# Final phase (expert-output summation, second layer norm, gated PLE addition, output store) processes the token tiles in a new order, with buffers and semaphore counts indexed by position

A Trainium2 kernel in raw Bass, reviewed for correctness before it was run.

## The reference

~~~python
import jax, jax.numpy as jnp
from jax import lax
import numpy as np
D_MODEL = 1024
BATCH = 1
SEQ = 512
DEPTH = 1
DEC_BATCH = 8
DEC_SEQ = 8
PAST_LEN = 2048
PAGE_SIZE = 128
N_HEADS = 8
HEAD_DIM = 64
ATT_WIDTH = N_HEADS * HEAD_DIM
IDX_HEADS = 4
IDX_DIM = 64
TOP_K_MAX = 256
Q_BLOCK = 128
ROPE_THETA = 10000.0
POOL_WINDOWS = (2, 4, 8, 16)
POOL_GROUPS = 4
POOL_WIDTH = 512
POOL_GW = POOL_WIDTH // POOL_GROUPS
POOL_STATE = 15
N_EXPERTS = 64
TOP_K_EXPERTS = 8
N_GROUPS = 8
TOPK_GROUPS = 4
EXPERT_DIM = 256
SHARED_DIM = 256
ROUTED_SCALE = 2.5
PLE_DIM = 256
LN_EPS = 1e-5
DN_ALPHA = (2 * DEPTH) ** 0.25
DN_BETA = (8 * DEPTH) ** -0.25
IN_SIZES = (ATT_WIDTH, HEAD_DIM, HEAD_DIM, IDX_HEADS * IDX_DIM, IDX_DIM, IDX_HEADS, POOL_WIDTH, D_MODEL, D_MODEL)
IN_WIDTH = sum(IN_SIZES)
kernel_name = 'dsa_pool_hybrid_moe_step'
def layer_norm(x, g, b):
    xf = x.astype(jnp.float32)
    mu = jnp.mean(xf, axis=-1, keepdims=True)
    var = jnp.mean(jnp.square(xf - mu), axis=-1, keepdims=True)
    return ((xf - mu) * lax.rsqrt(var + LN_EPS) * g + b).astype(x.dtype)
def rope(x, pos):
    d = x.shape[-1]
    inv = ROPE_THETA ** (-jnp.arange(0, d, 2, dtype=jnp.float32) / d)
    ang = pos.astype(jnp.float32)[:, None] * inv[None, :]
    cos = jnp.cos(ang)[:, None, :]
    sin = jnp.sin(ang)[:, None, :]
    xf = x.astype(jnp.float32)
    x1, x2 = xf[..., : d // 2], xf[..., d // 2:]
    return jnp.concatenate([x1 * cos - x2 * sin, x2 * cos + x1 * sin], axis=-1).astype(x.dtype)
def project_in(x, pos, w_in):
    B, T, _ = x.shape
    offs = np.cumsum(IN_SIZES)[:-1].tolist()
    q, k, v, qi, ki, wi, u, ga, gb = jnp.split(x @ w_in, offs, axis=-1)
    q = rope(q.reshape(B, T, N_HEADS, HEAD_DIM), pos)
    k = rope(k[:, :, None, :], pos)[:, :, 0]
    qi = rope(qi.reshape(B, T, IDX_HEADS, IDX_DIM), pos)
    ki = rope(ki[:, :, None, :], pos)[:, :, 0]
    wi = wi * IDX_HEADS ** -0.5
    return q, k, v, qi, ki, wi, u, ga, gb
def sparse_attention(q, qi, wi, q_pos, k, v, ki, top_k):
    B, T = q.shape[:2]
    L = k.shape[1]
    k_pos = jnp.arange(L, dtype=jnp.int32)
    dots = jnp.einsum('bthd,bsd->bths', qi.astype(jnp.float32), ki.astype(jnp.float32)) * IDX_DIM ** -0.5
    score = jnp.einsum('bth,bths->bts', wi.astype(jnp.float32), jax.nn.relu(dots))
    admissible = k_pos[None, :] <= q_pos[:, None]
    score = jnp.where(admissible[None], score, -jnp.inf)
    _, idx = lax.top_k(score, top_k)
    valid = idx <= q_pos[None, :, None]
    gather = jax.vmap(lambda rows, ids: rows[ids])
    k_sel = gather(k, idx).astype(jnp.float32)
    v_sel = gather(v, idx).astype(jnp.float32)
    logits = jnp.einsum('bthd,btkd->bthk', q.astype(jnp.float32), k_sel) * HEAD_DIM ** -0.5
    logits = jnp.where(valid[:, :, None, :], logits, -jnp.inf)
    p = jax.nn.softmax(logits, axis=-1)
    o = jnp.einsum('bthk,btkd->bthd', p, v_sel)
    return o.reshape(B, T, ATT_WIDTH).astype(q.dtype)
def prompt_attention(q, qi, wi, k, v, ki):
    B, T = q.shape[:2]
    nb = T // Q_BLOCK
    top_k = min(TOP_K_MAX, T // 4)
    def to_blocks(a):
        return jnp.moveaxis(a.reshape((B, nb, Q_BLOCK) + a.shape[2:]), 1, 0)
    def block(args):
        qb, qib, wib, pb = args
        return sparse_attention(qb, qib, wib, pb, k, v, ki, top_k)
    pos = jnp.arange(T, dtype=jnp.int32).reshape(nb, Q_BLOCK)
    out = lax.map(block, (to_blocks(q), to_blocks(qi), to_blocks(wi), pos))
    return jnp.moveaxis(out, 0, 1).reshape(B, T, ATT_WIDTH)
def pool_mix(u_ext, pos, w_grp, scale):
    B = u_ext.shape[0]
    P = POOL_STATE
    T = u_ext.shape[1] - P
    cs = jnp.cumsum(u_ext.astype(jnp.float32), axis=1)
    cs = jnp.concatenate([jnp.zeros_like(cs[:, :1]), cs], axis=1)
    u_new = u_ext[:, P:].astype(jnp.float32)
    outs = []
    for g, w in enumerate(POOL_WINDOWS):
        sl = slice(g * POOL_GW, (g + 1) * POOL_GW)
        win_sum = cs[:, P + 1:P + T + 1, sl] - cs[:, P + 1 - w:P + T + 1 - w, sl]
        count = jnp.minimum(pos + 1, w).astype(jnp.float32)[None, :, None]
        outs.append(win_sum / count - u_new[:, :, sl])
    r = jnp.stack(outs, axis=2)
    r = jnp.einsum('btgc,gcd->btgd', r, w_grp.astype(jnp.float32)).reshape(B, T, POOL_WIDTH)
    return (r * scale).astype(u_ext.dtype)
def merge_out(attn, pool, ga, gb, w_att_out, w_pool_out, w_out):
    return (jax.nn.sigmoid(ga) * (attn @ w_att_out) + jax.nn.sigmoid(gb) * (pool @ w_pool_out)) @ w_out
def swiglu(x, w13, w2):
    a, b = jnp.split(x @ w13, 2, axis=-1)
    return (jax.nn.silu(a) * b) @ w2
def moe(h, w_router, router_bias, w_exp13, w_exp2, w_sh13, w_sh2):
    N = h.shape[0]
    s = jax.nn.sigmoid((h @ w_router).astype(jnp.float32))
    sb = s + router_bias.astype(jnp.float32)
    grp = sb.reshape(N, N_GROUPS, N_EXPERTS // N_GROUPS)
    grp_score = jnp.sum(lax.top_k(grp, 2)[0], axis=-1)
    _, gidx = lax.top_k(grp_score, TOPK_GROUPS)
    gmask = jnp.sum(jax.nn.one_hot(gidx, N_GROUPS, dtype=jnp.float32), axis=1) > 0
    emask = jnp.repeat(gmask, N_EXPERTS // N_GROUPS, axis=1)
    _, eidx = lax.top_k(jnp.where(emask, sb, -jnp.inf), TOP_K_EXPERTS)
    gate = jnp.take_along_axis(s, eidx, axis=1)
    gate = gate / jnp.sum(gate, axis=-1, keepdims=True) * ROUTED_SCALE
    combine = jnp.einsum('nk,nke->ne', gate, jax.nn.one_hot(eidx, N_EXPERTS, dtype=jnp.float32)).astype(h.dtype)
    y = swiglu(h, w_sh13, w_sh2)
    for e in range(N_EXPERTS):
        y = y + combine[:, e:e + 1] * swiglu(h, w_exp13[e], w_exp2[e])
    return y
def setup_inputs(seed: int = 0) -> dict:
    key = jax.random.key(seed)
    keys = jax.random.split(key, 32)
    def nrm(i, shape, scale=1.0):
        return jax.random.normal(keys[i], shape, jnp.float32) * scale
    n_pages = PAST_LEN // PAGE_SIZE
    n_used = DEC_BATCH * n_pages
    n_phys = n_used + max(1, n_used // 4)
    page_table = jax.random.permutation(keys[0], n_phys)[:n_used].reshape(DEC_BATCH, n_pages).astype(jnp.int32)
    return {
        'x_prompt': nrm(1, (BATCH, SEQ, D_MODEL)),
        'x_sample': nrm(2, (DEC_BATCH, DEC_SEQ, D_MODEL)),
        'cache_k': nrm(3, (DEPTH, n_phys, PAGE_SIZE, HEAD_DIM)),
        'cache_v': nrm(4, (DEPTH, n_phys, PAGE_SIZE, HEAD_DIM)),
        'cache_kidx': nrm(5, (DEPTH, n_phys, PAGE_SIZE, IDX_DIM)),
        'state_pool': nrm(6, (DEPTH, DEC_BATCH, POOL_STATE, POOL_WIDTH)),
        'page_table': page_table,
        'p_prompt': nrm(7, (DEPTH, BATCH, SEQ, PLE_DIM)),
        'p_sample': nrm(8, (DEPTH, DEC_BATCH, DEC_SEQ, PLE_DIM)),
        'w_in': nrm(9, (DEPTH, D_MODEL, IN_WIDTH), D_MODEL ** -0.5),
        'w_att_out': nrm(10, (DEPTH, ATT_WIDTH, D_MODEL), ATT_WIDTH ** -0.5),
        'w_pool_grp': nrm(11, (DEPTH, POOL_GROUPS, POOL_GW, POOL_GW), POOL_GW ** -0.5),
        'pool_scale': 1.0 + nrm(12, (DEPTH, POOL_WIDTH), 0.05),
        'w_pool_out': nrm(13, (DEPTH, POOL_WIDTH, D_MODEL), POOL_WIDTH ** -0.5),
        'w_out': nrm(14, (DEPTH, D_MODEL, D_MODEL), D_MODEL ** -0.5 * DN_BETA),
        'ln1_g': 1.0 + nrm(15, (DEPTH, D_MODEL), 0.05),
        'ln1_b': nrm(16, (DEPTH, D_MODEL), 0.02),
        'w_router': nrm(17, (DEPTH, D_MODEL, N_EXPERTS), D_MODEL ** -0.5),
        'router_bias': nrm(18, (DEPTH, N_EXPERTS), 0.01),
        'w_exp13': nrm(19, (DEPTH, N_EXPERTS, D_MODEL, 2 * EXPERT_DIM), D_MODEL ** -0.5),
        'w_exp2': nrm(20, (DEPTH, N_EXPERTS, EXPERT_DIM, D_MODEL), EXPERT_DIM ** -0.5 * DN_BETA),
        'w_sh13': nrm(21, (DEPTH, D_MODEL, 2 * SHARED_DIM), D_MODEL ** -0.5),
        'w_sh2': nrm(22, (DEPTH, SHARED_DIM, D_MODEL), SHARED_DIM ** -0.5 * DN_BETA),
        'ln2_g': 1.0 + nrm(23, (DEPTH, D_MODEL), 0.05),
        'ln2_b': nrm(24, (DEPTH, D_MODEL), 0.02),
        'w_ple_in': nrm(25, (DEPTH, PLE_DIM, D_MODEL), PLE_DIM ** -0.5),
        'w_ple_gate': nrm(26, (DEPTH, D_MODEL, D_MODEL), D_MODEL ** -0.5),
    }
def reference(x_prompt, x_sample, cache_k, cache_v, cache_kidx, state_pool, page_table, p_prompt, p_sample,
              w_in, w_att_out, w_pool_grp, pool_scale, w_pool_out, w_out, ln1_g, ln1_b,
              w_router, router_bias, w_exp13, w_exp2, w_sh13, w_sh2, ln2_g, ln2_b, w_ple_in, w_ple_gate):
    B, S, D = x_prompt.shape
    DB, T, _ = x_sample.shape
    past = page_table.shape[1] * cache_k.shape[2]
    pos_p = jnp.arange(S, dtype=jnp.int32)
    pos_s = past + jnp.arange(T, dtype=jnp.int32)
    top_k_s = min(TOP_K_MAX, (past + T) // 4)
    xp, xs = x_prompt, x_sample
    kp_l, vp_l, kip_l, pp_l, ks_l, vs_l, kis_l, ps_l = [], [], [], [], [], [], [], []
    for i in range(DEPTH):
        q, k, v, qi, ki, wi, u, ga, gb = project_in(xp, pos_p, w_in[i])
        attn_p = prompt_attention(q, qi, wi, k, v, ki)
        u_ext = jnp.concatenate([jnp.zeros((B, POOL_STATE, POOL_WIDTH), u.dtype), u], axis=1)
        pool_p = pool_mix(u_ext, pos_p, w_pool_grp[i], pool_scale[i])
        mix_p = merge_out(attn_p, pool_p, ga, gb, w_att_out[i], w_pool_out[i], w_out[i])
        kp_l.append(k); vp_l.append(v); kip_l.append(ki); pp_l.append(u_ext[:, -POOL_STATE:])
        qs, ks, vs, qis, kis, wis, us, gas, gbs = project_in(xs, pos_s, w_in[i])
        k_all = jnp.concatenate([cache_k[i][page_table].reshape(DB, past, HEAD_DIM), ks], axis=1)
        v_all = jnp.concatenate([cache_v[i][page_table].reshape(DB, past, HEAD_DIM), vs], axis=1)
        ki_all = jnp.concatenate([cache_kidx[i][page_table].reshape(DB, past, IDX_DIM), kis], axis=1)
        attn_s = sparse_attention(qs, qis, wis, pos_s, k_all, v_all, ki_all, top_k_s)
        us_ext = jnp.concatenate([state_pool[i].astype(us.dtype), us], axis=1)
        pool_s = pool_mix(us_ext, pos_s, w_pool_grp[i], pool_scale[i])
        mix_s = merge_out(attn_s, pool_s, gas, gbs, w_att_out[i], w_pool_out[i], w_out[i])
        ks_l.append(ks); vs_l.append(vs); kis_l.append(kis); ps_l.append(us_ext[:, -POOL_STATE:])
        h = jnp.concatenate([(DN_ALPHA * xp + mix_p).reshape(B * S, D), (DN_ALPHA * xs + mix_s).reshape(DB * T, D)], axis=0)
        h = layer_norm(h, ln1_g[i], ln1_b[i])
        h = layer_norm(DN_ALPHA * h + moe(h, w_router[i], router_bias[i], w_exp13[i], w_exp2[i], w_sh13[i], w_sh2[i]), ln2_g[i], ln2_b[i])
        pe = jnp.concatenate([p_prompt[i].reshape(B * S, PLE_DIM), p_sample[i].reshape(DB * T, PLE_DIM)], axis=0).astype(h.dtype)
        h = h + jax.nn.sigmoid(h @ w_ple_gate[i]) * (pe @ w_ple_in[i])
        xp = h[:B * S].reshape(B, S, D)
        xs = h[B * S:].reshape(DB, T, D)
    return (xp, xs, jnp.stack(kp_l), jnp.stack(vp_l), jnp.stack(kip_l), jnp.stack(pp_l),
            jnp.stack(ks_l), jnp.stack(vs_l), jnp.stack(kis_l), jnp.stack(ps_l))
_drawn_inputs = setup_inputs
def setup_inputs(seed=0):
    import zlib
    import numpy as np
    out = dict(_drawn_inputs(seed))
    spreads = {}
    factors = {'ln2_b': 3.171}
    for name, (base, spread) in spreads.items():
        noise = np.random.default_rng([zlib.crc32(name.encode()), seed]).standard_normal(out[name].shape)
        drawn = base * np.exp(spread * noise) if base else spread * noise
        out[name] = __import__('jax').numpy.asarray(drawn.astype(out[name].dtype))
    for name, factor in factors.items():
        out[name] = (out[name] * factor).astype(out[name].dtype)
    return out
~~~

## The kernel before

This version passed the check below.

Parts that the change does not touch are left out, as marked.

~~~python
from contextlib import ExitStack
import concourse.bass as bass
from concourse import mybir
P = 128
D = 1024
KT = D // P
SEQ = 512
DB = 8
DT = 8
NS = DB * DT
NTOK = SEQ + NS
PAST = 2048
PAGE = 128
NPG = PAST // PAGE
SK = PAST + DT
H = 8
HD = 64
IH = 4
IDX = 64
PW = 512
PG = 4
PST = 15
NE = 64
TOPE = 8
ED = 256
PLE = 256
TOP_P = 128
TOP_S = 256
ALPHA = 2 ** 0.25
EPS = 1e-5
SCALE_ROUTED = 2.5
CAP = 128
BIG = 8192.0
STRUCK = -3.4e38
BARRED = -3.0e38
STRUCK_TEST = -3.3e38
MASKED = -1e30
F32 = mybir.dt.float32
BF16 = mybir.dt.bfloat16
I32 = mybir.dt.int32
U32 = mybir.dt.uint32
ALU = mybir.AluOpType
ACT = mybir.ActivationFunctionType
AX = mybir.AxisListType.X
ROWS = [128, 128, 128, 128, 64]
NT = len(ROWS)
KEYS = [128 * (t + 1) for t in range(4)]
SP_OFF = [0, 128, 384, 768]
QC, KVC, UC, GAC, GBC = 0, 512, 964, 1476, 2500
KVW = UC - KVC
CONSTS = {}
_at = 0
for _name, _w in (("ident", 128), ("upper", 128), ("ones", 128), ("iota", 128), ("hmask", 4), ("selT", 32),
                  ("icount", 64), ("newmask", 8), ("tokid", 5), ("gid", 32), ("sel", 256), ("rep", 512), ("mhalf", 1), ("blocks", 4)):
    CONSTS[_name] = (_at, _w)
    _at += _w
NCONST = _at
def constants():
    import numpy as np
# ... lines 60 to 67 left out
    put("iota", np.tile(np.where(p < CAP, p, -5)[None, :], (P, 1)))
# ... lines 69 to 73 left out
    put("icount", np.tile(ic.reshape(1, 64), (P, 1)))
# ... lines 75 to 77 left out
    put("gid", np.tile(np.repeat(np.arange(8), 4)[None, :], (P, 1)))
# ... lines 79 to 88 left out
    put("blocks", np.tile(CAP * np.arange(1, 5)[None, :], (P, 1)))
    put("mhalf", np.full((P, 1), -0.5))
    pos = np.concatenate([np.arange(SEQ), np.tile(PAST + np.arange(DT), DB)]).astype(np.float32)
# ... lines 92 to 98 left out
def plan_banks():
# ... lines 100 to 153 left out
    add(("pt",) + heads[0], "dve")
    for n, (t, h) in enumerate(heads):
        if n + 3 < len(heads):
            add(("l",) + heads[n + 3], "dve")
# ... lines 158 to 196 left out
def build(nc, a, o):
    jobs = plan_banks()
    NB = 6
# ... lines 200 to 209 left out
    with ctx:
        def sem(name):
            return ctx.enter_context(nc.semaphore(name))
        KB = 1024
        ARENA = 212800
        arena = ctx.enter_context(nc.sbuf_tensor("arena", [P, ARENA // 4], F32))
# ... lines 216 to 220 left out
        LG = GATE + 40 * KB
        SS = LG + 4 * SK * 4
        REL = SS + SK * 4
        SPR = REL + SK * 4
        XT = SPR + sum(KEYS) * 4
        QT = XT + 18 * KB
        PV = QT + 18 * KB
# ... lines 228 to 264 left out
        KEY_SLOTS = 4
        POOL_PAGES = 8
# ... lines 267 to 331 left out
        UNROLL = 8
        meta = at(SMALL + 6400, UNROLL * 4).rearrange("p (s k) -> p s k", s=UNROLL)
        metai = meta.bitcast(U32)
        WSLOT = 24 * KB
# ... lines 336 to 359 left out
        ps = [ctx.enter_context(nc.psum_tensor(f"ps{i}", [P, 512], F32)) for i in range(8)]
        h_dram = nc.dram_tensor("h_rows", [NTOK, D], F32, kind="Internal").ap()
        y_dram = nc.dram_tensor("y_rows", [NTOK * TOPE, D], F32, kind="Internal").ap()
# ... lines 363 to 373 left out
        RING_ITEMS = [("wq", w_in[:, :, QC:QC + 512], ("q", NT - 1)), ("wkv", w_in[:, :, KVC:UC], ("kv", NT - 1)),
# ... lines 375 to 478 left out
        mul_done = sem("ple_product_done")
        out_ready = sem("out_ready")
        stored = sem("outputs_stored")
        order = {"pe": [], "act": [], "dve": []}
# ... lines 483 to 510 left out
        V_STEPS, P_STEPS = 6, 5
        def further(eng, body, before=None):
# ... lines 513 to 520 left out
            return extra * NE
        def load_pages(eng, b, parts, done, first=0, last=NPG):
            with eng.Fori(first // 4, last // 4) as g4:
                page = [eng.value_load(pages[0:1, bass.ds(b * NPG + 4 * g4 + j, 1)], min_val=0, max_val=a["n_phys"] - 1) for j in range(4)]
                for j in range(4):
                    for table, dest in parts:
                        eng.dma_start(dest(4 * g4 + j), a[table][0][bass.ds(page[j], 1)].rearrange("a p d -> p (a d)")).then_inc(done, 16)
        def load_keys(eng, b, done, first, last):
            s = b % KEY_SLOTS
            if b >= KEY_SLOTS:
                filled(eng, ("kT", b - KEY_SLOTS, 3))
            load_pages(eng, b, (("cache_kidx", lambda g: knat[s][:, bass.ds(g, 1), 0:IDX][:, 0, :]),
                                ("cache_k", lambda g: knat[s][:, bass.ds(g, 1), IDX:][:, 0, :])), done[s], first, last)
        def load_values(eng, b):
            load_pages(eng, b, (("cache_v", lambda g: values[:, bass.ds(b * NPG + g, 1), :][:, 0, :]),), v_in[b % 2])
        block = ctx.enter_context(nc.Block())
        @block.sync
        def _(sp):
# ... lines 539 to 567 left out
            sp.dma_start(xr[0:NS, 4, :], xsm).then_inc(xr_in, 16)
            sp.dma_start(lng, a["ln1_g"].partition_broadcast(P)).then_inc(ln_in, 16)
            sp.dma_start(lnb, a["ln1_b"].partition_broadcast(P)).then_inc(ln_in, 16)
            sp.dma_start(wrout, a["w_router"][0].rearrange("(k p) e -> p k e", p=P)).then_inc(ln_in, 16)
            sp.dma_start(rbias, a["router_bias"].partition_broadcast(P)).then_inc(ln_in, 16)
# ... lines 573 to 590 left out
            sp.wait_ge(sh_done, 1)
            sp.dma_start(wpg, a["w_ple_gate"][0].rearrange("(k p) n -> p k n", p=P)).then_inc(fin_in, 16)
            sp.wait_ge(down, 2 * NE)
            sp.dma_start(wpin, a["w_ple_in"][0].rearrange("(k p) n -> p k n", p=P)).then_inc(fin_in, 16)
            sp.dma_start(pnat[:, 0:4, :], a["p_prompt"].rearrange("a b (t p) n -> p (a b t) n", p=P)).then_inc(fin_in, 16)
            sp.dma_start(pnat[0:NS, 4, :], a["p_sample"].rearrange("a b t n -> (a b t) n")).then_inc(fin_in, 16)
            sp.dma_start(g2, a["ln2_g"].partition_broadcast(P)).then_inc(norm2_in, 16)
            sp.dma_start(b2, a["ln2_b"].partition_broadcast(P)).then_inc(norm2_in, 16)
            def further_weights(n, e):
                sp.wait_ge(ov_done, n + 1)
                sp.dma_start(w13[0], a["w_exp13"][0][bass.ds(e, 1)].rearrange("a (k p) n -> p (a k) n", p=P)).then_inc(ov_w, 16)
                sp.dma_start(w2[0], a["w_exp2"][0][bass.ds(e, 1)].rearrange("a (k p) n -> p (a k) n", p=P)).then_inc(ov_w, 16)
            rounds = further(sp, further_weights)
            sp.wait_ge(ov_done, rounds + 1)
            for t in range(NT):
                if t >= 2:
                    sp.wait_ge(y_summed, t - 1)
                sp.dma_start(yt[t % 2][0:ROWS[t]], y_dram[TOPE * P * t:TOPE * (P * t + ROWS[t]), :].rearrange("(p j) n -> p j n", j=TOPE)).then_inc(y_in[t % 2], 16)
            yp = o["y_prompt"].rearrange("a (t p) n -> p (a t) n", p=P)
            ysm = o["y_sample"].rearrange("b t n -> (b t) n")
            for t in range(NT):
                sp.wait_ge(out_ready, 2 * t + 2)
                sp.dma_start(yp[:, t, :] if t < 4 else ysm, m[0:ROWS[t], t, :]).then_inc(stored, 16)
            sp.wait_ge(stored, 16 * NT)
            all_rows_stored(sp)
            sp.wait_ge(ust_out, 48)
        @block.gpsimd
        def _(pool):
            count = [0]
            def link(ins):
                count[0] += 1
                ins.then_inc(pstep, 1)
                pool.wait_ge(pstep, count[0])
            pool.dma_start(rotary, a["rotary"].rearrange("(t p) c d -> p t c d", p=P)).then_inc(rotary_in, 16)
            pool.dma_start(pages, a["page_table"].rearrange("b g -> (b g)").unsqueeze(0)).then_inc(pages_in, 16)
            pool.dma_start(pscale, a["pool_scale"][0].rearrange("(g p) -> p g", p=P), allow_slow_non_contiguous=True).then_inc(aux_in, 16)
            for s in range(2):
                ins = nc.gpsimd.memset(rowsR[:, s, 4:8, 0:HD], 0.0)
            ins.then_inc(rows_cleared, 1)
            def some_keys(b):
# ... lines 631 to 643 left out
            pool.dma_start(v_new, o["v_sample"][0].rearrange("b t d -> t b d")).then_inc(vnew_in, 16)
            link(nc.gpsimd.memset(scoreP[0], 0.0))
            nc.gpsimd.affine_select(out=scoreP[0], in_=scoreP[0], compare_op=ALU.is_ge, fill=MASKED, base=0,
                                    pattern=[[-1, P]], channel_multiplier=1).then_inc(barred, 1)
            for t in range(1, 4):
                pool.wait_ge(summed, t)
                diag = scoreP[t][:, P * t:P * t + P]
                nc.gpsimd.affine_select(out=diag, in_=diag, compare_op=ALU.is_ge, fill=BARRED, base=0,
                                        pattern=[[-1, P]], channel_multiplier=1).then_inc(barred, 1)
            link(nc.gpsimd.memset(uext[:, :, 0:PST], 0.0))
            nc.gpsimd.memset(uext[:, :, PST + SEQ:528], 0.0).then_inc(cleared, 1)
            for b in range(4, DB):
                some_keys(b)
# ... lines 657 to 667 left out
            for g in range(PG):
# ... lines 669 to 672 left out
                for lv in range(g + 1):
                    d = 2 ** lv
                    j0 = 2 ** (lv + 1) - 1
                    nc.gpsimd.tensor_tensor(win[lv % 2][:, j0:527], src[:, j0:527], src[:, j0 - d:527 - d], ALU.add)
                    link(nc.gpsimd.tensor_tensor(wins[lv % 2][:, :, j0:23], srcs[:, :, j0:23], srcs[:, :, j0 - d:23 - d], ALU.add))
                    src, srcs = win[lv % 2], wins[lv % 2]
                u = uext[:, g, :]
                nc.gpsimd.tensor_scalar(src[:, 31:527], src[:, 31:527], 1.0 / w, None, ALU.mult)
                nc.gpsimd.tensor_scalar(srcs[:, :, 15:23], srcs[:, :, 15:23], 1.0 / w, None, ALU.mult)
                link(nc.gpsimd.tensor_tensor(src[:, 15:31], src[:, 15:31], icount[:, g, :], ALU.mult))
                link(nc.gpsimd.tensor_tensor(u[:, 15:527], src[:, 15:527], u[:, 15:527], ALU.subtract))
                us = uexs[:, g, :, 15:23]
                nc.gpsimd.tensor_tensor(us, srcs[:, :, 15:23], us, ALU.subtract).then_inc(pooled, 1)
            for n, (t, c) in enumerate([(t, c) for t in range(NT) for c in range(2)]):
                read(pool, ("pm", t, c))
                r = ROWS[t]
                nc.gpsimd.tensor_tensor(m[0:r, t, 512 * c:512 * c + 512], m[0:r, t, 512 * c:512 * c + 512], pmt[n % 2][0:r, :], ALU.mult).then_inc(mixed, 1)
            pool.wait_ge(mixed, 2 * NT)
            for b in range(1, DB, 2):
                load_values(pool, b)
            for t in range(NT):
                r = ROWS[t]
                pool.wait_ge(var_ready, t + 1)
                nc.gpsimd.tensor_tensor(rstd[0:r, t:t + 1], mv[0:r, t, 1:2], const("mhalf", r), ALU.pow).then_inc(rstd_ready, 1)
                pool.wait_ge(h_ready, t + 1)
                pool.dma_start(h_dram[P * t:P * t + r, :], m[0:r, t, :]).then_inc(h_stored, 16)
            pool.wait_ge(h_stored, 16 * NT)
            pool.wait_ge(sh_done, 1)
            for s in range(2):
                ins = nc.gpsimd.memset(xg[s], 0.0)
            ins.then_inc(xg_clear, 1)
            pool.wait_ge(xg_clear, 1)
            last_row, last_choice = pool.to_reg(NTOK - 1), pool.to_reg(NTOK * TOPE - 1)
            def gather(e, k):
                pool.wait_ge(meta_ready, e + 1)
# ... lines 708 to 713 left out
            def scatter(e, k):
                pool.wait_ge(ya, e + 1)
                pool.wait_ge(yb, e + 1)
                pool.sem_inc(passed_pool, 1)
                pool.indirect_dma_start(out=y_dram, out_offset=bass.IndirectOffsetOnAxis(ap=metai[:, k, 1:2], axis=0),
                                        in_=ye[k % 2], in_offset=None,
                                        bounds_check=last_choice, oob_is_err=False).then_inc(scattered[k % 2], 16)
# ... lines 721 to 738 left out
            def further_rows(n, e):
                pool.wait_ge(ov_v, V_STEPS * n + 3)
                pool.sem_inc(passed_pool, 1)
                pool.indirect_dma_start(out=xg[0], out_offset=None, in_=h_dram,
                                        in_offset=bass.IndirectOffsetOnAxis(ap=metai[:, 0, 0:1], axis=0),
                                        bounds_check=last_row, oob_is_err=False).then_inc(ov_g, 16)
                pool.wait_ge(ov_v, V_STEPS * n + 7)
                pool.sem_inc(passed_pool, 1)
                pool.indirect_dma_start(out=y_dram, out_offset=bass.IndirectOffsetOnAxis(ap=metai[:, 0, 1:2], axis=0),
                                        in_=ye[0], in_offset=None,
                                        bounds_check=last_choice, oob_is_err=False).then_inc(ov_s, 16)
                pool.wait_ge(ov_s, 16 * n + 16)
                pool.sem_inc(ov_done, 1)
            further(pool, further_rows)
            def choices(t):
                r = ROWS[t]
                pool.wait_ge(y_in[t % 2], 16 * (t // 2 + 1))
                link(nc.gpsimd.tensor_tensor(yt[t % 2][0:r, 5, :], yt[t % 2][0:r, 5, :], yt[t % 2][0:r, 6, :], ALU.add))
                nc.gpsimd.tensor_tensor(yt[t % 2][0:r, 5, :], yt[t % 2][0:r, 5, :], yt[t % 2][0:r, 7, :], ALU.add).then_inc(pool_summed, 1)
            def add_gated(t):
                r = ROWS[t]
                for c in range(2):
                    n = 2 * t + c
                    cs = slice(512 * c, 512 * c + 512)
                    pool.wait_ge(mul_done, n + 1)
                    nc.gpsimd.tensor_tensor(m[0:r, t, cs], m[0:r, t, cs], sg[n % 4][0:r, :], ALU.add).then_inc(out_ready, 1)
            choices(0)
            for t in range(NT):
                r = ROWS[t]
                pool.wait_ge(var2, t + 1)
                nc.gpsimd.tensor_tensor(rstdb[0:r, t:t + 1], mvb[0:r, t, 1:2], const("mhalf", r), ALU.pow).then_inc(rstd2, 1)
                if t + 1 < NT:
                    choices(t + 1)
                if t >= 1:
                    add_gated(t - 1)
            add_gated(NT - 1)
        @block.scalar
        def _(act):
            def copy(out, in_, scale=1.0):
                return nc.scalar.activation(out, in_, ACT.Copy, scale=scale)
            for t in range(NT):
                b = take(act, ("xT", t, 0))
                frees(copy(xT[:, 0:4, span(t)], b[:, :].rearrange("p (k n) -> p k n", k=4)[:, :, 0:ROWS[t]]), ("xT", t, 0))
            for t in range(NT):
                n = ROWS[t]
                for i in range(2):
                    b = take(act, ("rt", t, i))
                    heads4 = b[:, :].rearrange("p (k n) -> p k n", k=4)[:, :, 0:n]
                    if t < 4:
                        ins = copy(qT[:, 4 * i:4 * i + 4, span(t)], heads4)
                    else:
                        ins = copy(qTs[:, :, 4 * i:4 * i + 4, :].rearrange("p b h t -> p h b t"),
                                   heads4.rearrange("p h (b t) -> p h b t", b=DB))
                    frees(ins, ("rt", t, i))
                b = take(act, ("rt", t, 2))
                frees(copy(kk_prompt[:, span(t)] if t < 4 else kk_new, b[:, 0:n]), ("rt", t, 2))
            c_idx = IDX ** -0.5 * IH ** -0.5
            for n, (t, h) in enumerate([(t, h) for t in range(1, 4) for h in range(IH)]):
                b = take(act, ("dot", t, h))
                if n == 0:
# ... lines 799 to 802 left out
            def keysT(b):
                for i in (1, 3):
                    bk = take(act, ("kT", b, i))
                    frees(copy(kkT[b % 2][:, 512 * i:512 * i + 512], bk[:, :]), ("kT", b, i))
            act.wait_ge(rel_used, 12)
            keysT(0)
            for b in range(DB):
# ... lines 810 to 818 left out
                if 1 <= b <= PG:
# ... lines 820 to 823 left out
                    bk = take(act, ("u", g, 0))
                    frees(copy(uext[:, g, PST:PST + SEQ], bk[:, :]), ("u", g, 0))
                    bk = take(act, ("u", g, 1))
                    copy(uflat[:, g, :], bk[:, 0:NS])
                    frees(copy(uexs[:, g, :, PST:], bk[:, 0:NS].rearrange("p (b n) -> p b n", b=DB)), ("u", g, 1))
            bk = take(act, ("st",))
            frees(copy(uexs[:, :, :, 0:PST], bk[:, 0:480].rearrange("p (g b n) -> p g b n", g=PG, b=DB)), ("st",))
            bk = take(act, ("uo", 0))
            ins = copy(ust[0:PST, 0, :], bk[0:PST, :])
            frees(ins, ("uo", 0))
            bk = take(act, ("uo", 1))
            frees(copy(ust[0:NS, 1, :], bk[0:NS, :]), ("uo", 1))
            for c in range(2):
                for t in range(NT):
# ... lines 838 to 841 left out
            for g in range(PG):
                bk = take(act, ("pp", g, 0))
                frees(copy(poolT[:, g, 0:SEQ], bk[:, :], scale=pscale[:, g:g + 1]), ("pp", g, 0))
                bk = take(act, ("pp", g, 1))
                frees(copy(poolT[:, g, SEQ:], bk[:, 0:NS], scale=pscale[:, g:g + 1]), ("pp", g, 1))
            for n, (t, c) in enumerate([(t, c) for t in range(NT) for c in range(2)]):
                bk = take(act, ("pm", t, c))
                if n >= 2:
                    act.wait_ge(mixed, n - 1)
                frees(copy(pmt[n % 2][0:ROWS[t], :], bk[0:ROWS[t], :]), ("pm", t, c))
            for c in range(2):
                for t in range(NT):
# ... lines 854 to 863 left out
            def att_copy(t):
                bk = take(act, ("at", t))
                frees(copy(attnT[:, :, span(t)], bk[:, :].rearrange("p (k n) -> p k n", k=4)), ("at", t))
            exp_p(0)
            exp_p(1)
            for n, (t, h) in enumerate(heads):
                if n + 2 < len(heads):
                    exp_p(n + 2)
                if n + 1 < len(heads) and n % 2 == 0:
                    t1, h1 = heads[n + 1]
                    bk = take(act, ("pt", t1, h1))
                    frees(copy(probsT[(n + 1) % 2][:, 0:KEYS[t1]], bk[:, 0:KEYS[t1]]), ("pt", t1, h1))
                if h == 0 and t > 0:
                    att_copy(t - 1)
            att_copy(3)
            for p in range(4):
# ... lines 880 to 882 left out
                for i in (1, 3):
                    bk = take(act, ("ps", p, i))
                    frees(copy(probsTS[p % 2][:, 4 * i:4 * i + 4, :], bk[:, :].rearrange("p (k n) -> p k n", k=4)), ("ps", p, i))
            for t in range(NT):
                r = ROWS[t]
                bk = take(act, ("mT", t, 0))
                frees(copy(mT[:, 0:4, span(t)], bk[:, :].rearrange("p (k n) -> p k n", k=4)[:, :, 0:r]), ("mT", t, 0))
            for t in range(NT):
                r = ROWS[t]
                for i in range(2):
                    bk = take(act, ("hT", t, i))
                    frees(copy(hT[:, 4 * i:4 * i + 4, span(t)], bk[:, :].rearrange("p (k n) -> p k n", k=4)[:, :, 0:r]), ("hT", t, i))
            for t in range(NT):
                r = ROWS[t]
# ... lines 897 to 904 left out
            for t in range(NT):
                r = ROWS[t]
                bk = take(act, ("s13T", t))
                frees(copy(shaT[:, :, span(t)], bk[:, 0:256].rearrange("p (k n) -> p k n", k=2)[:, :, 0:r]), ("s13T", t))
            def xgT_half(e, k):
                act.wait_ge(turned, 2 * e + 1)
                copy(xgT[k % 2][:, 0:4, :], ps[4][:, :].rearrange("p (k n) -> p k n", k=4)).then_inc(xta, 1)
            def y_half(e, k):
                act.wait_ge(down, 2 * e + 1)
                if not (isinstance(e, int) and e < 2):
                    act.wait_ge(scattered[k % 2], 8 * e - 8 * (k % 2))
                copy(ye[k % 2][:, 0:512], ps[2][:, :], scale=meta[:, k, 2:3]).then_inc(ya, 1)
            def expert(i, k, first=False, last=False):
                act.wait_ge(up, i + 1)
# ... lines 919 to 925 left out
                act.wait_ge(act_turned, i + 1)
                copy(eactT[k % 2], ps[7][:, 0:256].rearrange("p (k n) -> p k n", k=2)).then_inc(actT_ready, 1)
            act.wait_ge(sh_done, 1)
            xgT_half(0, 0)
# ... lines 930 to 938 left out
                act.wait_ge(ov_p, P_STEPS * n + 3)
                nc.scalar.activation(esig[0], ps[0][:, 0:ED], ACT.Sigmoid).then_inc(ov_a, 1)
            further(act, further_sigmoid)
            for t in range(NT):
                r = ROWS[t]
                act.wait_ge(pe_turned, t + 1)
                copy(peT[:, :, span(t)], ps[6][:, 0:256].rearrange("p (k n) -> p k n", k=2)[:, :, 0:r]).then_inc(pe_read, 1)
            for t in range(NT):
                r = ROWS[t]
                for c in range(2):
                    act.wait_ge(pin_up, 2 * t + c + 1)
                    copy(pin[t][0:r, 512 * c:512 * c + 512], ps[2 + c][0:r, :]).then_inc(pin_saved, 1)
            for t in range(NT):
                r = ROWS[t]
                for i in range(2):
                    act.wait_ge(h2_turned, 2 * t + i + 1)
                    copy(h2T[t % 2][:, 4 * i:4 * i + 4, 0:r], ps[4 + i][:, :].rearrange("p (k n) -> p k n", k=4)[:, :, 0:r]).then_inc(h2_read, 1)
                for c in range(2):
                    n = 2 * t + c
                    act.wait_ge(gate_up, n + 1)
                    if n >= 4:
                        act.wait_ge(out_ready, n - 3)
                    nc.scalar.activation(sg[n % 4][0:r, :], ps[n % 4][0:r, :], ACT.Sigmoid).then_inc(sg_ready, 1)
        @block.tensor
        def _(pe):
            mm = nc.tensor.matmul
            def turn4(key, srcs, rows, cols=P):
                b = claim(pe, key)
                for j, src in enumerate(srcs):
                    ins = nc.tensor.transpose(b[0:cols, P * j:P * j + rows], src, ident[0:rows, 0:rows])
                fills(ins, key)
# ... lines 970 to 974 left out
            def project(key, t, w, width, last=None):
                b = claim(pe, key)
                for k in range(KT):
                    ins = mm(b[0:ROWS[t], 0:width], xT[:, k, span(t)], w[:, k, 0:width], start=(k == 0), stop=(k == KT - 1))
                fills(ins, key)
                return ins
# ... lines 981 to 1014 left out
            for b in range(DB):
# ... lines 1016 to 1039 left out
                if 1 <= b <= PG:
                    g = b - 1
                    w = weights(pe, "wu")
                    for i, (c0, c1) in enumerate(((0, SEQ), (SEQ, NTOK))):
                        key = ("u", g, i)
                        bk = claim(pe, key)
                        for k in range(KT):
                            ins = mm(bk[:, 0:c1 - c0], w[:, k, P * g:P * g + P], xT[:, k, c0:c1], start=(k == 0), stop=(k == KT - 1))
                        fills(ins, key)
            pe.wait_ge(aux_in, 48)
# ... lines 1050 to 1183 left out
            for t in range(NT):
                pe.wait_ge(h_ready, t + 1)
                for i in range(2):
                    turn4(("hT", t, i), [m[0:ROWS[t], t, P * k:P * k + P] for k in range(4 * i, 4 * i + 4)], ROWS[t])
# ... lines 1188 to 1238 left out
            def up_x(e, k):
# ... lines 1240 to 1242 left out
                if not (isinstance(e, int) and e < 2):
                    pe.wait_ge(act_ready, e - 1)
                for kk in range(KT):
                    ins = mm(ps[k % 2][:, :], xgT[k % 2][:, kk, :], w13[k % 4][:, kk, :], start=(kk == 0), stop=(kk == KT - 1))
                ins.then_inc(up, 1)
            def down_x(e, k):
# ... lines 1249 to 1286 left out
            def further_products(n, e):
# ... lines 1288 to 1292 left out
                pe.wait_ge(ov_g, 16 * n + 16)
                for kk in range(KT):
                    ins = nc.tensor.transpose(ps[4 + kk // 4][:, P * (kk % 4):P * (kk % 4) + P], xg[0][:, P * kk:P * kk + P], ident)
                ins.then_inc(ov_p, 1)
                pe.wait_ge(ov_w, 32 * n + 32)
                pe.wait_ge(ov_v, V_STEPS * n + 4)
                for kk in range(KT):
                    ins = mm(ps[0][:, :], xgT[0][:, kk, :], w13[0][:, kk, :], start=(kk == 0), stop=(kk == KT - 1))
                ins.then_inc(ov_p, 1)
                pe.wait_ge(ov_v, V_STEPS * n + 5)
# ... lines 1303 to 1319 left out
                ins.then_inc(pe_turned, 1)
            pe.wait_ge(pe_read, NT)
            for t in range(NT):
                r = ROWS[t]
                for c in range(2):
                    n = 2 * t + c
                    if n >= 2:
                        pe.wait_ge(pin_saved, n - 1)
                    for k in range(2):
                        ins = mm(ps[2 + c][0:r, :], peT[:, k, span(t)], wpin[:, k, 512 * c:512 * c + 512], start=(k == 0), stop=(k == 1))
                    ins.then_inc(pin_up, 1)
            pe.wait_ge(pin_saved, 2 * NT)
            for t in range(NT):
                r = ROWS[t]
                pe.wait_ge(h2_ready, t + 1)
                for i in range(2):
                    if t >= 1:
                        pe.wait_ge(h2_read, 2 * t)
                    for j in range(4):
                        k = 4 * i + j
                        ins = nc.tensor.transpose(ps[4 + i][:, P * j:P * j + r], m[0:r, t, P * k:P * k + P], ident[0:r, 0:r])
                    ins.then_inc(h2_turned, 1)
                pe.wait_ge(h2_read, 2 * t + 2)
                for c in range(2):
                    n = 2 * t + c
                    if n >= 4:
                        pe.wait_ge(sg_ready, n - 3)
                    for k in range(KT):
                        ins = mm(ps[n % 4][0:r, :], h2T[t % 2][:, k, 0:r], wpg[:, k, 512 * c:512 * c + 512], start=(k == 0), stop=(k == KT - 1))
                    ins.then_inc(gate_up, 1)
        @block.vector
        def _(dve):
            v = nc.vector
            steps = [0]
            def link(ins):
                steps[0] += 1
                ins.then_inc(step, 1)
                dve.wait_ge(step, steps[0])
            def mine(key):
                read(dve, key)
            for t in range(NT):
# ... lines 1361 to 1409 left out
            ins.then_inc(comb_ready, 1)
            for n, (t, h) in enumerate([(t, h) for t in range(1, 4) for h in range(IH)]):
                read(dve, ("dot", t, h))
                rel = relP[n % 4][:, 0:KEYS[t]]
# ... lines 1414 to 1503 left out
            probs_copy(0)
            for n, (t, h) in enumerate(heads):
                if n + 3 < len(heads):
                    row_max(n + 3)
# ... lines 1508 to 1551 left out
            dve.wait_ge(mixed, 2 * NT)
            for n, (t, c) in enumerate([(t, c) for t in range(NT) for c in range(2)]):
                r = ROWS[t]
                key = ("m1", t, c)
# ... lines 1556 to 1563 left out
                r = ROWS[t]
                b = take(dve, ("mT", t, 1))
                frees(v.tensor_copy(mT[:, 4:8, span(t)], b[:, :].rearrange("p (k n) -> p k n", k=4)[:, :, 0:r]), ("mT", t, 1))
            dve.wait_ge(xr_in, 16 * NT)
            dve.wait_ge(ln_in, 64)
            def norm_stats(t, st, mean_var, var_sem):
                r = ROWS[t]
                for c in range(2):
                    ins = v.bn_stats(st[0:r, c, :], m[0:r, t, 512 * c:512 * c + 512])
                link(ins)
                link(v.bn_aggr(mean_var[0:r, t, :], st[0:r, :, :]))
                v.tensor_scalar(mean_var[0:r, t, 1:2], mean_var[0:r, t, 1:2], EPS, None, ALU.add).then_inc(var_sem, 1)
            def norm_apply(t, mean_var, rs, rstd_sem, gamma, beta, done):
                r = ROWS[t]
                row = m[0:r, t, :]
                dve.wait_ge(rstd_sem, t + 1)
                link(v.scalar_tensor_tensor(out=row, in0=row, scalar=mean_var[0:r, t, 0:1], in1=gamma[0:r, :], op0=ALU.subtract, op1=ALU.mult))
                v.scalar_tensor_tensor(out=row, in0=row, scalar=rs[0:r, t:t + 1], in1=beta[0:r, :], op0=ALU.mult, op1=ALU.add).then_inc(done, 1)
            for t in range(NT):
                r = ROWS[t]
                for c in range(2):
                    key = ("wo", c, t)
                    b = take(dve, key)
                    cs = slice(512 * c, 512 * c + 512)
                    frees(v.scalar_tensor_tensor(out=m[0:r, t, cs], in0=xr[0:r, t, cs], scalar=ALPHA, in1=b[0:r, :],
                                                 op0=ALU.mult, op1=ALU.add), key)
                mine(("wo", 1, t))
                norm_stats(t, stat6, mv, var_ready)
                if t >= 1:
                    norm_apply(t - 1, mv, rstd, rstd_ready, lng, lnb, h_ready)
            norm_apply(NT - 1, mv, rstd, rstd_ready, lng, lnb, h_ready)
            link(v.tensor_scalar(tok8[:, 0:5], const("tokid"), float(TOPE), -BIG, ALU.mult, ALU.add))
            for t in range(NT):
                r = ROWS[t]
                read(dve, ("r", t))
                sr = sS[0:r, t, :]
                link(v.tensor_tensor(sbt[0:r, :], sr, rbias[0:r, :], ALU.add))
                for g in range(8):
                    ins = v.max(g88[0:r, g, :], sbt[0:r, 8 * g:8 * g + 8])
                link(ins)
                link(v.tensor_tensor(gsum[0:r, :], g88[0:r, :, 0], g88[0:r, :, 1], ALU.add))
                link(v.max(gtop[0:r, :], gsum[0:r, :]))
                link(v.max_index(gidx[0:r, :], gtop[0:r, :], gsum[0:r, :]))
# ... lines 1607 to 1732 left out
                dve.wait_ge(ov_a, n + 1)
                v.tensor_tensor(esig[0], ps[0][:, 0:ED], esig[0], ALU.mult).then_inc(silu_done, 1)
                dve.wait_ge(silu_done, n + NE + 1)
                v.tensor_tensor(eact[0], ps[0][:, ED:512], esig[0], ALU.mult).then_inc(ov_v, 1)
                dve.wait_ge(ov_p, P_STEPS * n + 4)
                v.tensor_copy(eactT[0], ps[7][:, 0:256].rearrange("p (k n) -> p k n", k=2)).then_inc(ov_v, 1)
                dve.wait_ge(ov_p, P_STEPS * n + 5)
                for c in range(2):
                    ins = v.tensor_scalar(ye[0][:, 512 * c:512 * c + 512], ps[2 + c][:, :], meta[:, 0, 2:3], None, ALU.mult)
                ins.then_inc(ov_v, 1)
            further(dve, further_steps, next_block)
            dve.wait_ge(norm2_in, 32)
            def choices(t):
                r = ROWS[t]
                dve.wait_ge(y_in[t % 2], 16 * (t // 2 + 1))
                for j in range(5):
                    link(v.tensor_tensor(m[0:r, t, :], m[0:r, t, :], yt[t % 2][0:r, j, :], ALU.add))
                dve.wait_ge(pool_summed, t + 1)
                v.tensor_tensor(m[0:r, t, :], m[0:r, t, :], yt[t % 2][0:r, 5, :], ALU.add).then_inc(y_summed, 1)
                dve.wait_ge(y_summed, t + 1)
                norm_stats(t, stat6b, mvb, var2)
            def gated(t):
                r = ROWS[t]
                for c in range(2):
                    n = 2 * t + c
                    cs = slice(512 * c, 512 * c + 512)
                    dve.wait_ge(sg_ready, n + 1)
                    v.tensor_tensor(sg[n % 4][0:r, :], pin[t][0:r, cs], sg[n % 4][0:r, :], ALU.mult).then_inc(mul_done, 1)
            choices(0)
            for t in range(NT):
                norm_apply(t, mvb, rstdb, rstd2, g2, b2, h2_ready)
                if t + 1 < NT:
                    choices(t + 1)
                if t >= 1:
                    gated(t - 1)
            gated(NT - 1)
        for who in ("act", "dve"):
            want = [key for key, w_ in jobs if w_ == who]
            got = order[who] + ([("s13", t) for t in range(0)])
            assert got == want, (who, [x for x in zip(got, want) if x[0] != x[1]][:2], len(got), len(want))
        assert order["pe"] == [key for key, _ in jobs]
_INS = ['x_prompt', 'x_sample', 'cache_k', 'cache_v', 'cache_kidx', 'state_pool', 'page_table', 'p_prompt', 'p_sample',
        'w_in', 'w_att_out', 'w_pool_grp', 'pool_scale', 'w_pool_out', 'w_out', 'ln1_g', 'ln1_b', 'w_router',
        'router_bias', 'w_exp13', 'w_exp2', 'w_sh13', 'w_sh2', 'ln2_g', 'ln2_b', 'w_ple_in', 'w_ple_gate']
_OUTS = [('y_prompt', (1, 512, 1024)), ('y_sample', (8, 8, 1024)), ('k_prompt', (1, 1, 512, 64)),
         ('v_prompt', (1, 1, 512, 64)), ('kidx_prompt', (1, 1, 512, 64)), ('pool_prompt', (1, 1, 15, 512)),
         ('k_sample', (1, 8, 8, 64)), ('v_sample', (1, 8, 8, 64)), ('kidx_sample', (1, 8, 8, 64)),
         ('pool_sample', (1, 8, 15, 512))]
def kernel(**inputs):
# ... lines 1782 to 1789 left out
    for name, x in data.items():
        arrays[f"in_{name}"] = x
        a[name] = nc.dram_tensor(f"in_{name}", x.shape, _mybir.dt.from_np(x.dtype), kind="ExternalInput").ap()
    a["n_phys"] = data["cache_k"].shape[1]
    for name, shape in _OUTS:
        o[name] = nc.dram_tensor(f"out_{name}", shape, F32, kind="ExternalOutput").ap()
# ... lines 1796 to 1799 left out
~~~

## The change

The last phase walked the five token tiles in natural order and so ended on the 64-row sample tile. The change adds `LAST_ORDER = [4, 0, 1, 2, 3]` so that the short tile goes first and fills the cross-engine pipeline sooner. Rotating buffers and semaphore thresholds follow the position in that order, while the data (`m`, `mvb`, `rstdb`, `pin`, DRAM rows) still follow the tile number. `norm_apply` takes the position as an extra argument because the first layer norm, which keeps natural order, also calls it.

~~~diff
--- before.py
+++ after.py
@@ -43,8 +43,9 @@
 ACT = mybir.ActivationFunctionType
 AX = mybir.AxisListType.X
 ROWS = [128, 128, 128, 128, 64]
 NT = len(ROWS)
+LAST_ORDER = [4, 0, 1, 2, 3]
 KEYS = [128 * (t + 1) for t in range(4)]
 SP_OFF = [0, 128, 384, 768]
 QC, KVC, UC, GAC, GBC = 0, 512, 964, 1476, 2500
 KVW = UC - KVC
@@ -601,16 +602,16 @@
                 sp.dma_start(w13[0], a["w_exp13"][0][bass.ds(e, 1)].rearrange("a (k p) n -> p (a k) n", p=P)).then_inc(ov_w, 16)
                 sp.dma_start(w2[0], a["w_exp2"][0][bass.ds(e, 1)].rearrange("a (k p) n -> p (a k) n", p=P)).then_inc(ov_w, 16)
             rounds = further(sp, further_weights)
             sp.wait_ge(ov_done, rounds + 1)
-            for t in range(NT):
-                if t >= 2:
-                    sp.wait_ge(y_summed, t - 1)
-                sp.dma_start(yt[t % 2][0:ROWS[t]], y_dram[TOPE * P * t:TOPE * (P * t + ROWS[t]), :].rearrange("(p j) n -> p j n", j=TOPE)).then_inc(y_in[t % 2], 16)
+            for i, t in enumerate(LAST_ORDER):
+                if i >= 2:
+                    sp.wait_ge(y_summed, i - 1)
+                sp.dma_start(yt[i % 2][0:ROWS[t]], y_dram[TOPE * P * t:TOPE * (P * t + ROWS[t]), :].rearrange("(p j) n -> p j n", j=TOPE)).then_inc(y_in[i % 2], 16)
             yp = o["y_prompt"].rearrange("a (t p) n -> p (a t) n", p=P)
             ysm = o["y_sample"].rearrange("b t n -> (b t) n")
-            for t in range(NT):
-                sp.wait_ge(out_ready, 2 * t + 2)
+            for i, t in enumerate(LAST_ORDER):
+                sp.wait_ge(out_ready, 2 * i + 2)
                 sp.dma_start(yp[:, t, :] if t < 4 else ysm, m[0:ROWS[t], t, :]).then_inc(stored, 16)
             sp.wait_ge(stored, 16 * NT)
             all_rows_stored(sp)
             sp.wait_ge(ust_out, 48)
@@ -749,29 +750,30 @@
                                         bounds_check=last_choice, oob_is_err=False).then_inc(ov_s, 16)
                 pool.wait_ge(ov_s, 16 * n + 16)
                 pool.sem_inc(ov_done, 1)
             further(pool, further_rows)
-            def choices(t):
-                r = ROWS[t]
-                pool.wait_ge(y_in[t % 2], 16 * (t // 2 + 1))
-                link(nc.gpsimd.tensor_tensor(yt[t % 2][0:r, 5, :], yt[t % 2][0:r, 5, :], yt[t % 2][0:r, 6, :], ALU.add))
-                nc.gpsimd.tensor_tensor(yt[t % 2][0:r, 5, :], yt[t % 2][0:r, 5, :], yt[t % 2][0:r, 7, :], ALU.add).then_inc(pool_summed, 1)
-            def add_gated(t):
+            def choices(i):
+                r = ROWS[LAST_ORDER[i]]
+                pool.wait_ge(y_in[i % 2], 16 * (i // 2 + 1))
+                link(nc.gpsimd.tensor_tensor(yt[i % 2][0:r, 5, :], yt[i % 2][0:r, 5, :], yt[i % 2][0:r, 6, :], ALU.add))
+                nc.gpsimd.tensor_tensor(yt[i % 2][0:r, 5, :], yt[i % 2][0:r, 5, :], yt[i % 2][0:r, 7, :], ALU.add).then_inc(pool_summed, 1)
+            def add_gated(i):
+                t = LAST_ORDER[i]
                 r = ROWS[t]
                 for c in range(2):
-                    n = 2 * t + c
+                    n = 2 * i + c
                     cs = slice(512 * c, 512 * c + 512)
                     pool.wait_ge(mul_done, n + 1)
                     nc.gpsimd.tensor_tensor(m[0:r, t, cs], m[0:r, t, cs], sg[n % 4][0:r, :], ALU.add).then_inc(out_ready, 1)
             choices(0)
-            for t in range(NT):
-                r = ROWS[t]
-                pool.wait_ge(var2, t + 1)
+            for i, t in enumerate(LAST_ORDER):
+                r = ROWS[t]
+                pool.wait_ge(var2, i + 1)
                 nc.gpsimd.tensor_tensor(rstdb[0:r, t:t + 1], mvb[0:r, t, 1:2], const("mhalf", r), ALU.pow).then_inc(rstd2, 1)
-                if t + 1 < NT:
-                    choices(t + 1)
-                if t >= 1:
-                    add_gated(t - 1)
+                if i + 1 < NT:
+                    choices(i + 1)
+                if i >= 1:
+                    add_gated(i - 1)
             add_gated(NT - 1)
         @block.scalar
         def _(act):
             def copy(out, in_, scale=1.0):
@@ -947,15 +949,15 @@
                 r = ROWS[t]
                 for c in range(2):
                     act.wait_ge(pin_up, 2 * t + c + 1)
                     copy(pin[t][0:r, 512 * c:512 * c + 512], ps[2 + c][0:r, :]).then_inc(pin_saved, 1)
-            for t in range(NT):
+            for q, t in enumerate(LAST_ORDER):
                 r = ROWS[t]
                 for i in range(2):
-                    act.wait_ge(h2_turned, 2 * t + i + 1)
-                    copy(h2T[t % 2][:, 4 * i:4 * i + 4, 0:r], ps[4 + i][:, :].rearrange("p (k n) -> p k n", k=4)[:, :, 0:r]).then_inc(h2_read, 1)
+                    act.wait_ge(h2_turned, 2 * q + i + 1)
+                    copy(h2T[q % 2][:, 4 * i:4 * i + 4, 0:r], ps[4 + i][:, :].rearrange("p (k n) -> p k n", k=4)[:, :, 0:r]).then_inc(h2_read, 1)
                 for c in range(2):
-                    n = 2 * t + c
+                    n = 2 * q + c
                     act.wait_ge(gate_up, n + 1)
                     if n >= 4:
                         act.wait_ge(out_ready, n - 3)
                     nc.scalar.activation(sg[n % 4][0:r, :], ps[n % 4][0:r, :], ACT.Sigmoid).then_inc(sg_ready, 1)
@@ -1328,25 +1330,25 @@
                     for k in range(2):
                         ins = mm(ps[2 + c][0:r, :], peT[:, k, span(t)], wpin[:, k, 512 * c:512 * c + 512], start=(k == 0), stop=(k == 1))
                     ins.then_inc(pin_up, 1)
             pe.wait_ge(pin_saved, 2 * NT)
-            for t in range(NT):
-                r = ROWS[t]
-                pe.wait_ge(h2_ready, t + 1)
+            for q, t in enumerate(LAST_ORDER):
+                r = ROWS[t]
+                pe.wait_ge(h2_ready, q + 1)
                 for i in range(2):
-                    if t >= 1:
-                        pe.wait_ge(h2_read, 2 * t)
+                    if q >= 1:
+                        pe.wait_ge(h2_read, 2 * q)
                     for j in range(4):
                         k = 4 * i + j
                         ins = nc.tensor.transpose(ps[4 + i][:, P * j:P * j + r], m[0:r, t, P * k:P * k + P], ident[0:r, 0:r])
                     ins.then_inc(h2_turned, 1)
-                pe.wait_ge(h2_read, 2 * t + 2)
+                pe.wait_ge(h2_read, 2 * q + 2)
                 for c in range(2):
-                    n = 2 * t + c
+                    n = 2 * q + c
                     if n >= 4:
                         pe.wait_ge(sg_ready, n - 3)
                     for k in range(KT):
-                        ins = mm(ps[n % 4][0:r, :], h2T[t % 2][:, k, 0:r], wpg[:, k, 512 * c:512 * c + 512], start=(k == 0), stop=(k == KT - 1))
+                        ins = mm(ps[n % 4][0:r, :], h2T[q % 2][:, k, 0:r], wpg[:, k, 512 * c:512 * c + 512], start=(k == 0), stop=(k == KT - 1))
                     ins.then_inc(gate_up, 1)
         @block.vector
         def _(dve):
             v = nc.vector
@@ -1572,12 +1574,12 @@
                     ins = v.bn_stats(st[0:r, c, :], m[0:r, t, 512 * c:512 * c + 512])
                 link(ins)
                 link(v.bn_aggr(mean_var[0:r, t, :], st[0:r, :, :]))
                 v.tensor_scalar(mean_var[0:r, t, 1:2], mean_var[0:r, t, 1:2], EPS, None, ALU.add).then_inc(var_sem, 1)
-            def norm_apply(t, mean_var, rs, rstd_sem, gamma, beta, done):
+            def norm_apply(t, mean_var, rs, rstd_sem, gamma, beta, done, i):
                 r = ROWS[t]
                 row = m[0:r, t, :]
-                dve.wait_ge(rstd_sem, t + 1)
+                dve.wait_ge(rstd_sem, i + 1)
                 link(v.scalar_tensor_tensor(out=row, in0=row, scalar=mean_var[0:r, t, 0:1], in1=gamma[0:r, :], op0=ALU.subtract, op1=ALU.mult))
                 v.scalar_tensor_tensor(out=row, in0=row, scalar=rs[0:r, t:t + 1], in1=beta[0:r, :], op0=ALU.mult, op1=ALU.add).then_inc(done, 1)
             for t in range(NT):
                 r = ROWS[t]
@@ -1589,10 +1591,10 @@
                                                  op0=ALU.mult, op1=ALU.add), key)
                 mine(("wo", 1, t))
                 norm_stats(t, stat6, mv, var_ready)
                 if t >= 1:
-                    norm_apply(t - 1, mv, rstd, rstd_ready, lng, lnb, h_ready)
-            norm_apply(NT - 1, mv, rstd, rstd_ready, lng, lnb, h_ready)
+                    norm_apply(t - 1, mv, rstd, rstd_ready, lng, lnb, h_ready, t - 1)
+            norm_apply(NT - 1, mv, rstd, rstd_ready, lng, lnb, h_ready, NT - 1)
             link(v.tensor_scalar(tok8[:, 0:5], const("tokid"), float(TOPE), -BIG, ALU.mult, ALU.add))
             for t in range(NT):
                 r = ROWS[t]
                 read(dve, ("r", t))
@@ -1741,31 +1743,33 @@
                     ins = v.tensor_scalar(ye[0][:, 512 * c:512 * c + 512], ps[2 + c][:, :], meta[:, 0, 2:3], None, ALU.mult)
                 ins.then_inc(ov_v, 1)
             further(dve, further_steps, next_block)
             dve.wait_ge(norm2_in, 32)
-            def choices(t):
-                r = ROWS[t]
-                dve.wait_ge(y_in[t % 2], 16 * (t // 2 + 1))
+            def choices(i):
+                t = LAST_ORDER[i]
+                r = ROWS[t]
+                dve.wait_ge(y_in[i % 2], 16 * (i // 2 + 1))
                 for j in range(5):
-                    link(v.tensor_tensor(m[0:r, t, :], m[0:r, t, :], yt[t % 2][0:r, j, :], ALU.add))
-                dve.wait_ge(pool_summed, t + 1)
-                v.tensor_tensor(m[0:r, t, :], m[0:r, t, :], yt[t % 2][0:r, 5, :], ALU.add).then_inc(y_summed, 1)
-                dve.wait_ge(y_summed, t + 1)
+                    link(v.tensor_tensor(m[0:r, t, :], m[0:r, t, :], yt[i % 2][0:r, j, :], ALU.add))
+                dve.wait_ge(pool_summed, i + 1)
+                v.tensor_tensor(m[0:r, t, :], m[0:r, t, :], yt[i % 2][0:r, 5, :], ALU.add).then_inc(y_summed, 1)
+                dve.wait_ge(y_summed, i + 1)
                 norm_stats(t, stat6b, mvb, var2)
-            def gated(t):
+            def gated(i):
+                t = LAST_ORDER[i]
                 r = ROWS[t]
                 for c in range(2):
-                    n = 2 * t + c
+                    n = 2 * i + c
                     cs = slice(512 * c, 512 * c + 512)
                     dve.wait_ge(sg_ready, n + 1)
                     v.tensor_tensor(sg[n % 4][0:r, :], pin[t][0:r, cs], sg[n % 4][0:r, :], ALU.mult).then_inc(mul_done, 1)
             choices(0)
-            for t in range(NT):
-                norm_apply(t, mvb, rstdb, rstd2, g2, b2, h2_ready)
-                if t + 1 < NT:
-                    choices(t + 1)
-                if t >= 1:
-                    gated(t - 1)
+            for i in range(NT):
+                norm_apply(LAST_ORDER[i], mvb, rstdb, rstd2, g2, b2, h2_ready, i)
+                if i + 1 < NT:
+                    choices(i + 1)
+                if i >= 1:
+                    gated(i - 1)
             gated(NT - 1)
         for who in ("act", "dve"):
             want = [key for key, w_ in jobs if w_ == who]
             got = order[who] + ([("s13", t) for t in range(0)])
~~~

## The check

The check is the build for the chip, then a run in the instruction-level simulator with its race detector on. The run must end, and the outputs must be finite and agree with the reference within bounds. The ways it can end:

A. it passes
B. a data race: two accesses to the same memory (SBUF, PSUM or DRAM) that nothing orders, a PSUM bank conflict among them
C. a semaphore race: a wait that different increments can meet, or an increment or clear that is not ordered with a wait and can change what the wait sees
D. deadlock or hang: instructions wait on each other for ever, whether the build finds the cycle, the simulator stops, or the run times out
E. NaN or inf turns up in an output or on the way
F. wrong values: finite, but they differ from the reference by more than the check allows
G. a read of memory that was never written or still holds another tile's data, or an access out of bounds
H. the build refuses the kernel: no space, an operand or instruction that the hardware rules do not allow, or a check of the builder such as low-precision accumulation
I. the chip stops the program with an error

## The review, before the run

The main risk is a mix-up between position and tile number on one of the five engines, so each resource is traced below.

**`yt` and `y_in`.** SP loads position i into `yt[i % 2]` and increments `y_in[i % 2]`.
- Positions 0, 2, 4 (tiles 4, 1, 3) bring `y_in[0]` to 16, 32, 48. Positions 1, 3 (tiles 0, 2) bring `y_in[1]` to 16, 32.
- Pool and DVE both wait for `16 * (i // 2 + 1)`, which gives those values.
- Slot reuse waits on `sp.wait_ge(y_summed, i - 1)`. Position 2 therefore needs the DVE sum of position 0, which itself waited for `pool_summed`, so both readers are done. Two loads on one semaphore are never in flight together.
- `yt[0]` is first filled on 64 rows only. Every reader uses `0:r` with r = `ROWS[LAST_ORDER[i]]` = 64, and position 2 then writes all 128 rows. No unwritten row is read.

**DRAM rows.** For t = 4 the source slice is 4096 to 4608, which is 64 × 8 rows. The load follows the same `ov_done` wait that used to cover tile 0, whose rows also came from scatters of any expert. The output store picks `ysm` when t is 4 and waits `out_ready >= 2 * i + 2`, matching the order of Pool's `add_gated`.

**`var2`, `rstd2`, `h2_ready`.** DVE calls `choices(i)` in position order and raises `var2` once per call. Pool waits for i+1, writes column t of `rstdb` and raises `rstd2`. `norm_apply` waits for `i + 1` and reads column t. The first-norm calls pass `t - 1` and `NT - 1`, equal to the old thresholds.

**`h2T` and `ps[4]`, `ps[5]`.** PE waits for `h2_read >= 2 * q` before overwriting the transpose banks, and for `2 * q + 2` before the gate products. ACT waits for `2 * q + i + 1`. `h2T[q % 2]` is rewritten at q+2, after ACT has waited for both `gate_up` counts of q+1. With r = 64 at q = 0 the transposes write columns `P*j` to `P*j+64`, and the copy reads only `0:r`.

**`ps[0..3]` and `sg`.** n = 2q + c runs 0 to 9 on PE, ACT, DVE and Pool alike. PE waits `sg_ready >= n - 3`, and ACT waits `out_ready >= n - 3`, so bank and slot n−4 are free. Each gate group opens with `start=(k == 0)`, so a 64-row group followed by a 128-row group in one bank accumulates correctly.

**`pin[t]`.** It is still produced in natural order, but `pe.wait_ge(pin_saved, 2 * NT)` stands before the first `h2` transpose. Every `sg_ready`, and so every `gated`, follows all ten copies. Reading `pin[4]` first is safe.

**`m[:, 4, :]`.** DVE now starts on the tile that the earlier phases handled last. Those phases end before the 64 expert steps and the overflow rounds, where DVE waits on its own later completions (for example `silu_done`). The writes are therefore long ordered. PE finishes reading `m[t]` before `gate_up`, then `sg_ready`, `mul_done`, and only then Pool's add.

**Deadlock.** Pool runs `choices(i+1)` before `add_gated(i-1)`; DVE runs `norm_apply(i)`, `choices(i+1)`, `gated(i-1)`. SP issues all loads before it waits for outputs, and no load depends on an output. The wait graph is the old one with positions renamed.

**Numerics and shapes.** Per-tile arithmetic is unchanged. The 64-row shapes already ran at the end of the old order.

**Least trust.** The local name `q` in the ACT and PE functions would break the build if an omitted earlier line there read an outer `q`. An omitted caller of `norm_apply` would also fail for the extra argument. The visible names (`qT`, `qTs`) and the visible calls give no sign of either. An arena alias that relied on tile 4 being last is the other possibility, but every rotating slot is first used before any `pin` tile dies.

Chances: A 0.93, B 0.02, C 0.01, D 0.01, E 0.005, F 0.01, G 0.005, H 0.01, I 0.

Forecast: A.

## The result

The version passed the check.

## Which parts matter

Each of these was run through the same check:

- the change without its part at lines 951 to 1337 (from `for t in range(NT):`) of the kernel before: was refused by the build ("ValueError: Cannot take boolean of RuntimeValue at compile time! Try & or | instead /   line 1800, in kernel: build(nc, a, o) /   line 964, in build: @block.tensor")

## Why

The change holds because, in the reordered loops, every wait count and rotating slot follows the position in `LAST_ORDER`, while every data index follows the tile number, on all five engines.

**`yt` slots.** SP fills `yt[i % 2]` and raises `y_in[i % 2]`. Positions 0, 2, 4 bring the first semaphore to 16, 32, 48, and positions 1, 3 bring the second to 16, 32. DVE and Pool wait for `16 * (i // 2 + 1)`, the same numbers. `sp.wait_ge(y_summed, i - 1)` protects reuse, since DVE's last sum for a position also waits for `pool_summed`.

**Shared helper.** `norm_apply` serves both norms. The second norm waits `dve.wait_ge(rstd_sem, i + 1)`, and the first passes `t - 1` and `NT - 1`, which gives its old numbers. Had the wait stayed at `t + 1`, the first call on tile 4 would need `rstd2` at 5. That DVE call stands before `choices(1)`, which raises `var2` to 2. Pool's wait for `var2` at 2 stands before its second `rstd2` increment. DVE would wait for Pool and Pool for DVE, a hang (not run).

**`m` between engines.** `h2_ready` reaches 1 when tile 4 is normalised. PE waits for `q + 1` and reads `m[0:r, t, ...]` with t from the same list. PE in natural order would read tile 0 while only tile 4 was sure to be ready (not run).

**Output store.** SP waits `out_ready` for `2 * i + 2` and stores tile t. A store loop left in natural order would send tile 0 after two increments that belong to tile 4 (not run).

**PSUM banks and `sg`.** n = 2q + c runs 0 to 9 on PE and ACT, and n = 2i + c does so on DVE and Pool. `pe.wait_ge(sg_ready, n - 3)` frees the bank used at n − 4, and `act.wait_ge(out_ready, n - 3)` frees the `sg` slot. Each gate group opens with `start=(k == 0)`, so a 128-row group after a 64-row group in one bank starts fresh.

**`pin`.** It is still saved in natural order, but `pe.wait_ge(pin_saved, 2 * NT)` stands before the first final transpose. Reading `pin[4]` first is therefore safe.

**The run with a part left out.** Counting lines of the kernel before, 1337 is PE's `pe.wait_ge(h2_read, 2 * t)`. That variant thus restored the whole ACT loop but only the head of the PE loop. The kept tail still says `pe.wait_ge(h2_read, 2 * q + 2)` and `n = 2 * q + c`, with nothing in that loop binding `q`. The build stopped under `@block.tensor` with "Cannot take boolean of RuntimeValue at compile time!". This fits an earlier `q` that holds a runtime value and still reaches this code, so that `if n >= 4:` had no compile-time answer. The innermost frame is not printed, so that line is inferred. In the full change, `for q, t in enumerate(LAST_ORDER):` binds `q` to a plain integer just before its use.

**What stays open.** That variant never ran, so no run shows the engines working in different orders. The run also does not show where the earlier `q` is bound. The claims on order rest on reading the code and on the clean pass.

## On a chip

The check ran no chip, so whether starting with the 64-row tile saves time is supported by nothing shown. The Trainium skill's PSUM page says that two engines on one bank and quadrant at once raise an error on the chip; here the `sg_ready`, `gate_up`, `h2_turned` and `h2_read` waits in the code keep PE and ACT apart in the reordered loops, and the simulator's race detector raised no objection.

## The review in hindsight

The forecast was right. The deciding step was the trace of each semaphore by position and each data index by tile, including the two first-norm calls of `norm_apply` and the wait on all ten `pin` copies. That led to the sound summary "The wait graph is the old one with positions renamed".

It also put its least trust in the local name `q`, which is the name the partial run points at. The visible names were taken as giving "no sign" of an earlier read of an outer `q`; the build error suggests that an earlier `q` does reach the PE function, holding a runtime value. It did no harm because the loop rebinds it before use. The lines that would show this are left out, so the review could not settle it.

One real flaw is the closing claim that "every rotating slot is first used before any `pin` tile dies". No arena offsets are quoted for it, and the places of `pin` and of the rotating slots are in lines left out. It should have been marked as unchecked.

## What to carry to other kernels

When the order of a pipelined loop changes, sort every index into position (semaphore counts, rotating slots, banks) or item (data columns, DRAM rows, row counts), and check the split on each engine. A count raised by a loop left in its old order, such as `pin_saved` here, still follows that order. Check a helper shared with an unchanged loop at every call site. Make sure that a reused short name is bound in the same loop that uses it, since in a kernel with runtime loops a stale name can hold a runtime value, and a compile-time `if` on it is refused by the build.
